# A change to a kernel

A Trainium2 kernel in raw Bass. Each change is traced through the code before it is run; then its result is given, and at the end why.

## The inputs

From the reference program:

~~~python
D_MODEL = 1024
BATCH = 1
SEQ = 256
DEPTH = 2
GRID_W = 64
CTX_LEN = 256
N_MIXERS = 3
EPS = 1e-6
ROPE_BASE = 10000.0
Q_BLOCK = 128
N_MOD = 6
MLA_HEADS = 8
MLA_NOPE = 128
MLA_ROPE = 64
MLA_V = 128
MLA_Q_RANK = 384
MLA_KV_RANK = 256
HG_HEADS = 8
HG_DK = D_MODEL // HG_HEADS
HG_DV = D_MODEL // HG_HEADS
HG_CHUNK = 64
DF_HEADS = 8
DF_DQK = D_MODEL // (2 * DF_HEADS)
DF_DV = 2 * DF_DQK
D_FF = -(-(8 * D_MODEL) // (3 * 256)) * 256
N_MLA = (DEPTH + N_MIXERS - 1) // N_MIXERS
N_HG = (DEPTH + N_MIXERS - 2) // N_MIXERS
N_DF = DEPTH // N_MIXERS
A_HEADS = 8
A_KV_HEADS = 2
A_GROUP = A_HEADS // A_KV_HEADS
A_HEAD_DIM = 64
A_WIDTH = A_HEADS * A_HEAD_DIM
A_KV_WIDTH = A_KV_HEADS * A_HEAD_DIM
A_SCALE = A_HEAD_DIM ** -0.5
ROPE_THETA = 10000.0
ROPE_FREQS = A_HEAD_DIM // 4
B_GROUPS = 4
B_WIDTH = D_MODEL // 2
B_GROUP_DIM = B_WIDTH // B_GROUPS
POOL_WINDOWS = (2, 4, 8, 16)
EVEN_IN = A_WIDTH + 2 * A_KV_WIDTH + B_WIDTH
EVEN_OUT = A_WIDTH + B_WIDTH
C_HEADS = 16
def setup_inputs(seed=0):
    out = dict(first_inputs(seed))
    for name, value in second_inputs(seed + 1).items():
        if name != "x":
            out[name + "_2"] = value
    return out
def setup_inputs(seed=0):
    import zlib
    import numpy as np
    out = dict(_drawn_inputs(seed))
    spreads = {}
    factors = {'norm1_w': 4.713,
     'norm2_w': 5.658,
     'mla_q_norm_w': 8.0,
     'mla_kv_norm_w': 8.0,
     'mla_qn_w': 8.0,
     'mla_qr_w': 8.0,
     'mla_kn_w': 8.0,
     'mla_kr_w': 8.0,
     'hg_o_norm_w': 25.567,
     'a_q_gain_2': 64.0,
     'a_k_gain_2': 63.711,
     'na_rel_bias_2': 27.593,
     'moe_b_group_2': 64.0,
     'moe_b_expert_2': 58.384,
     'ctx_2': 4.573,
     'c_ctx_2': 5.497,
     'ada_b_2': 8.0,
     'norm_mix_g_2': 6.349,
     'norm_ffn_g_2': 8.0,
     'pool_w_2': 4.028,
     'pool_scale_2': 8.0,
     'odd_w_in_2': 3.927,
     'odd_w_out_2': 3.906,
     'moe_w_group_2': 6.681,
     'moe_w_expert_2': 6.608,
     'moe_w1_2': 6.276,
     'moe_w3_2': 5.834,
     'moe_w2_2': 5.814}
    for name, (base, spread) in spreads.items():
        noise = np.random.default_rng([zlib.crc32(name.encode()), seed]).standard_normal(out[name].shape)
        drawn = base * np.exp(spread * noise) if base else spread * noise
        out[name] = jnp.asarray(drawn.astype(out[name].dtype))
    for name, factor in factors.items():
        out[name] = (out[name] * factor).astype(out[name].dtype)
    return out
~~~

## The kernel

This version passes the check below. Parts that the changes do not touch are left out, as marked.

~~~python
import math
from collections import namedtuple
import numpy as np
import concourse.bass as bass
from concourse import mybir
F32 = mybir.dt.float32
I32 = mybir.dt.int32
ALU = mybir.AluOpType
ACT = mybir.ActivationFunctionType
AX = mybir.AxisListType
P = 128
D = 1024
KD = D // P
S = 256
# ... lines 15 to 39 left out
VECS = [("norm1", 2 * KD), ("norm2", 2 * KD), ("mla_q", 3), ("mla_kv", 2), ("mla_qn", 1), ("mla_qr", 1),
        ("mla_kn", 1), ("mla_kr", 1), ("hg_o", 1), ("hg_lb", 4 * KD), ("mix", 2 * KD), ("ffn", 2 * KD),
# ... lines 42 to 48 left out
    at, out = 0, {}
# ... lines 50 to 81 left out
    sign = np.where((np.arange(ROPE) // 16) % 2 == 0, -1.0, 1.0)
    by_row = cos[:ROPE, :S].T.reshape(2, P, ROPE), sin[:ROPE, :S].T.reshape(2, P, ROPE) * sign
    put("cos_rows", by_row[0].transpose(1, 0, 2))
    put("sin_rows", by_row[1].transpose(1, 0, 2))
    masks = np.zeros((2, P, 7, HD))
    q, t = p[:, None] % HD, np.arange(HD)[None, :]
    for l in range(6):
        w = 32 >> l
        same = q // (2 * w) == t // (2 * w)
        masks[0, :, l] = same & ((q // w) % 2 == 0) & ((t // w) % 2 == 1)
        masks[1, :, l] = same & ((q // w) % 2 == 1) & ((t // w) % 2 == 0)
    masks[:, :, 6] = q == t
    put("decay", masks.transpose(1, 0, 2, 3))
    start = np.clip(p % GRID - NA_COLS // 2, 0, GRID - NA_COLS)
    kc = tok % GRID
    inside = (kc[None, :] >= start[:, None]) & (kc[None, :] < start[:, None] + NA_COLS)
    put("near", np.where(inside, 0.0, NEG))
    pools = np.zeros((4, S, S), np.float32)
    for g, w in enumerate(POOLS):
        for t in range(S):
            lo, hi = max(t - w // 2, 0), min(t - w // 2 + w, S)
            pools[g, lo:hi, t] = np.float32(1) / np.float32(hi - lo)
            pools[g, t, t] -= 1
    put("pools", pools.reshape(4, 2, P, S).transpose(2, 0, 1, 3))
    put("slot", np.tile(np.arange(CAP), (P, 1)))
    put("prior", np.tile(np.arange(EPG, 0, -1), (P, 1)))
    put("rounds", np.tile(np.arange(8) * CAP, (P, 1)))
    put("stream", p[:, None] % 32 == np.arange(2)[None, :])
    put("eps", np.full((P, 1), EPS))
    put("token", p[:, None] + P * np.arange(NT)[None, :])
    return c
Boundary = namedtuple("Boundary", "sp pe act dve ready multiplied")
class Signal:
    def __init__(self, nc, name, base=FIRST):
        self.sem = nc.alloc_semaphore(name)
        self.base = base
    def at(self, n):
        return n + self.base
    def passed(self, n):
        self.base += n
class Chain:
    def __init__(self, eng, signal, turn=0, each=0):
        self.eng, self.counts, self.turn, self.each, self.n = eng, signal, turn, each, 0
    def __call__(self, ins):
        self.n += 1
        ins.then_inc(self.counts.sem, 1)
        self.eng.wait_ge(self.counts.sem, self.counts.at(self.turn * self.each + self.n))
def build(nc, io, out):
    act_, dve_, pe_ = nc.scalar, nc.vector, nc.tensor
    def sb(name, shape, dtype=F32):
        return nc.alloc_sbuf_tensor(name, shape, dtype)
    X = sb("X", [P, KD, T])
    A = sb("A", [P, KD, T])
    RING = sb("RING", [P, SLOTS, SLOT])
    BIG = sb("BIG", [P, FB * T])
    WORK = sb("WORK", [P, KD * T])
    MORE = sb("MORE", [P, KD * T])
    RS = sb("RS", [P, 5, T])
    ROOT, SIL = RS[:, 0:3, :], RS[:, 3:5, :]
    MODS = sb("MODS", [P, 4, 48, 2])
    GAIN = sb("GAIN", [P, 2, KD])
    CST = sb("CST", [P, NCON])
    V = sb("V", [P, NVEC])
    CS = sb("CS", [P, 2, KD, 32])
    SMALL = sb("SMALL", [P, 640])
    ROUNDS = sb("ROUNDS", [1, 1], I32)
    INDEX = [sb(f"INDEX{b}", [P, 1], I32) for b in range(2)]
    token_rows = nc.dram_tensor("token_rows", (T, D), F32).ap()
    rows_in = [Signal(nc, f"rows_in{b}", 0) for b in range(2)]
    PB = nc.alloc_psum_tensor("PB", [P, 8, T], F32)
    def con(name):
        return CST[:, CON[name][0]:CON[name][1]]
    def vec(name, a=0, b=None):
        x, y = VEC[name]
        return V[:, x + a:(y if b is None else x + b)]
    IDENT, ONES, PAIR, TURN, TRI = (con(n) for n in ("ident", "ones", "pair", "turn", "tri"))
    COS, SIN = con("cos"), con("sin")
    signals = {}
    def sig(name):
        if name not in signals:
            signals[name] = Signal(nc, name)
        return signals[name]
    loaded = [sig(f"loaded{s}") for s in range(SPOTS)]
    used = [sig(f"used{s}") for s in range(SPOTS)]
    for name in ("inputs_in", "stored", "dve_step", "act_step", "squared", "summed", "rooted", "normed",
                 "rotated", "roped", "mod_summed", "silu_made", "h_made", "drained", "projected",
                 "scored", "peaked", "exped", "shared", "flipped", "turned", "weighted", "carried",
                 "staged", "gated", "forgot", "logged", "summed_up", "decayed", "spread", "levelled",
                 "levels_ready", "kx_flipped", "kx_copied", "state_made", "state_copied", "products",
                 "attended", "read_out", "biased", "bias_in", "pooled", "pool_copied", "mixed",
                 "token_flipped", "token_copied", "routed", "group_exped", "second_exped", "ranked",
                 "rank_in", "picked", "gathered", "indices_made", "indexed", "rows_kept", "index_seen", "expert_silu", "expert_h",
                 "slots_out", "pick_flipped", "pick_copied", "scattered", "added", "rounds_in",
                 "cleared", "absed", "mod_flipped", "inverted", "second_in", "cvec_in", "consts_in", "x_in", "late_in",
                 "silued", "chunk_made", "gained", "latent_made", "latent_squared", "latent_rooted", "latent_normed",
                 "latent_flipped", "latent_copied", "unit_made", "value_copied", "unit_squared", "unit_summed",
                 "unit_rooted", "unit_normed", "unit_flipped", "unit_copied", "side_made", "mod_added",
                 "bounded", "q_made", "queried", "valued", "scanned", "level_exped", "read_in", "masked", "cross_made",
                 "cross_copied", "row_made", "row_kept", "row_squared", "row_summed", "row_rooted", "row_normed", "row_flipped", "row_copied",
                 "gains_in", "wide_in", "wide_silued", "dotted", "product_made", "out_squared", "out_rooted", "out_normed", "out_flipped", "out_copied",
                 "chunk_in0", "chunk_in1", "chunk_in2", "chunk_in3",
                 "xg_copied", "h_flipped", "h_copied", "y_copied", "weighed"):
        sig(name)
    def tile(s, k, n, at=0):
        return RING[:, s, at:at + k * n].rearrange("p (k n) -> p k n", k=k)
    def passed(**counts):
        for name, n in counts.items():
            signals[name].passed(n)
    def half(w):
        return slice(w * S, (w + 1) * S)
    with nc.Block() as block:
        @block.sync
        def _(sp):
            for s in signals.values():
                sp.sem_inc(s.sem, FIRST)
    def ada_of(layer):
        return io["ada_w"][layer] if layer == 0 else io["ada_rows"][layer - 1]
    def ada_bias(layer, at, n):
        x = VEC["ada_b"][0] + 48 * layer
        return V[:, bass.ds(at + x, n)].unsqueeze(2).broadcast_to([P, n, 2])
    def chunk_products(bank, layer, a, w):
        for k in range(4):
            last = pe_.matmul(PB[32 * k:32 * k + 32, bank, :], CS[:, layer // 2, 4 * a + k, :], w[:, k * T:(k + 1) * T],
                              start=a == 0, stop=a == 1)
        return last
    def chunk_flips(bank, at, row):
        for m in range(4):
            last = pe_.matmul(PB[:, bank, at + 2 * m:at + 2 * m + 2], row[:, m * P:(m + 1) * P], con("stream"),
                              start=True, stop=True)
        return last
    def opening(early):
        def spot(n):
            if n < 5:
                return BIG[:, n * SLOT:(n + 1) * SLOT]
            return MORE[:, (n - 5) * SLOT:(n - 4) * SLOT] if n < 7 else RING[:, 5, :]
        late = CON[LATE][0]
        ROW = RS[:, 1:5, :]
        items = [([X[:, k, :] for k in range(KD)], None, None, PB[:, 0, :], ONES, D, P)]
        with nc.Block() as block:
            @block.sync
            def _(sp):
                sp.dma_start(CS[:].rearrange("p a b c -> p (a b c)"), io["cvec"]).then_inc(sig("cvec_in").sem, 16)
                sp.dma_start(CST[:, 0:late], io["consts"]).then_inc(sig("consts_in").sem, 16)
                for w, name in enumerate(("xT", "ctxT")):
                    sp.dma_start(X[:, :, half(w)], io[name].rearrange("p (k t) -> p k t", k=KD)) \
                        .then_inc(sig("x_in").sem, 16)
                for c in range(4):
                    for a in range(2):
                        sp.dma_start(spot(2 * c + a), ada_of(0)[c, a]).then_inc(sig(f"chunk_in{c}").sem, 16)
                sp.dma_start(V[:], io["vecs"]).then_inc(sig("inputs_in").sem, 16)
                early(sp)
                sp.dma_start(CST[:, late:NCON], io["consts_late"]).then_inc(sig("late_in").sem, 16)
            @block.tensor
            def _(pe):
                pe.wait_ge(sig("consts_in").sem, sig("consts_in").at(16))
                for k in range(KD):
                    if k % 2 == 0:
                        pe.wait_ge(sig("squared").sem, sig("squared").at(k // 2 + 1))
                    else:
                        pe.wait_ge(sig("staged").sem, sig("staged").at(k // 2 + 1))
# ... lines 242 to 244 left out
                def turn_over(c):
                    pe.wait_ge(sig("drained").sem, sig("drained").at(c + 1))
# ... lines 247 to 256 left out
            def _(act):
# ... lines 258 to 264 left out
                for c in range(4):
                    act.wait_ge(sig("chunk_made").sem, sig("chunk_made").at(c + 1))
                    act_.activation(ROW[:, c, :], PB[:, 1 + c, :], ACT.Copy).then_inc(sig("drained").sem, 1)
# ... lines 268 to 273 left out
            def _(dve):
# ... lines 275 to 285 left out
                chain(dve_.tensor_tensor(MODS[:, 0, 0:16, :], PB[:, 5, 0:32].rearrange("p (n w) -> p n w", w=2),
                                         vec("ada_b", 0, 16).unsqueeze(2).broadcast_to([P, 16, 2]), ALU.add))
                for w in range(2):
                    last = dve_.scalar_tensor_tensor(
                        out=GAIN[:, w, :], in0=MODS[:, 0, KD:2 * KD, w], scalar=1.0, in1=vec("norm1", 0, KD),
# ... lines 291 to 298 left out
        passed(cvec_in=16, consts_in=16, x_in=32, inputs_in=16, silued=1, squared=KD // 2, staged=KD // 2, summed=1,
               rooted=1, chunk_made=4, drained=4, mod_flipped=4, dve_step=2, spread=KD, gained=1, normed=1,
# ... lines 301 to 312 left out
    def boundary(product, gain, layer, shift, scale, t, free, rest):
        at = {name: signal.base for name, signal in signals.items()}
# ... lines 315 to 318 left out
        if product:
            weights, nk, src, gate_layer, gate, tp = product
# ... lines 321 to 324 left out
        def sp_part(sp):
# ... lines 326 to 328 left out
            if product:
# ... lines 330 to 339 left out
        def pe_part(pe):
# ... lines 341 to 347 left out
            def add_squares(k):
                if product or k % 2 == 0:
                    pe.wait_ge(*of("squared", k + 1 if product else k // 2 + 1))
# ... lines 351 to 355 left out
            if product:
# ... lines 357 to 376 left out
        def act_part(act):
            act_.activation(SMALL[:, 639:640], con("eps"), ACT.Sqrt)
            for k in range(0, KD, 1 if product else 2):
                if product:
                    act.wait_ge(*of("added", k + 1))
# ... lines 382 to 390 left out
        def dve_part(dve):
            if not product:
# ... lines 393 to 400 left out
            if product:
                for m in range(KD):
# ... lines 403 to 407 left out
                    last.then_inc(sig("added").sem, 1)
# ... lines 409 to 419 left out
        def multiplied(eng):
            if product:
                eng.wait_ge(*of("product_made", KD))
        for s in range(2 if product else 0):
# ... lines 424 to 426 left out
        passed(product_made=KD if product else 0, added=KD if product else 0, squared=KD if product else KD // 2,
               staged=0 if product else KD // 2, summed=1, rooted=1, gained=1, inverted=1, spread=KD, normed=KD)
# ... lines 429 to 449 left out
    def feed_forward(join, w13, w2, layer, t, context=False, sides=()):
# ... lines 451 to 457 left out
        with nc.Block() as block:
# ... lines 459 to 477 left out
            def _(pe):
                def turn(i, first):
                    for s in range(2):
                        pe.wait_ge(loaded[s].sem, loaded[s].at(16 * (i + 1)))
                        pe.wait_ge(sig("h_made").sem, sig("h_made").at(2 * i + s - 1))
# ... lines 483 to 494 left out
            def _(act):
# ... lines 496 to 499 left out
                with act.Fori(0, turns) as i:
                    for s in range(2):
                        act.wait_ge(used[s].sem, used[s].at(i + 1))
                        act.wait_ge(sig("h_made").sem, sig("h_made").at(2 * i + s - 1))
                        act_.activation(SIL[:, s, 0:t], PB[:, 2 * s, 0:t], ACT.Silu).then_inc(sig("silu_made").sem, 1)
            @block.vector
            def _(dve):
# ... lines 507 to 531 left out
                with dve.Fori(0, turns) as i:
                    for s in range(2):
                        side_dots(shares[s], i + 1)
                        dve.wait_ge(sig("silu_made").sem, sig("silu_made").at(2 * i + s + 1))
                        dve_.tensor_tensor(hidden[:, 2 * i + s, 0:t], PB[:, 2 * s + 1, 0:t], SIL[:, s, 0:t],
                                           ALU.mult).then_inc(sig("h_made").sem, 1)
# ... lines 538 to 545 left out
        passed(silu_made=FB, h_made=FB, inputs_in=16 if context else 0)
# ... lines 547 to 552 left out
    def own(at, k, n=T):
# ... lines 554 to 623 left out
    def mla(gate_layer):
# ... lines 625 to 647 left out
        row, qr_row = vec("mla_row"), vec("qr_row")
# ... lines 649 to 660 left out
        with nc.Block() as block:
# ... lines 662 to 680 left out
            def _(pe):
# ... lines 682 to 774 left out
                def side_flips(h):
                    pe.wait_ge(sig("drained").sem, sig("drained").at(h + 1))
# ... lines 777 to 787 left out
            def _(act):
# ... lines 789 to 806 left out
                def unit_out(u):
                    g, t, bank = u // NT, u % NT, 4 * (u % 2)
                    heads = slice(4 * g, 4 * g + 4)
                    for n, (dst, gain) in enumerate(((KNT[:, heads, own_rows(t)], vec("mla_kn")),
                                                     (QNT[:, heads, own_rows(t)], vec("mla_qn")),
# ... lines 812 to 833 left out
                for h in range(HEADS):
# ... lines 835 to 853 left out
                    act_.activation(ROW[:, b, :], PB[:, 7, :], ACT.Copy).then_inc(sig("drained").sem, 1)
# ... lines 855 to 954 left out
        passed(latent_made=NT, latent_squared=NT, latent_rooted=NT, latent_normed=NT, latent_flipped=NT, latent_copied=NT,
               unit_made=4 * units, value_copied=units, unit_squared=units, unit_summed=units, unit_rooted=units,
               unit_normed=2 * units, unit_flipped=3 * units, unit_copied=3 * units, scored=2 * n, peaked=2 * n,
               exped=2 * n, shared=2 * n, flipped=2 * n, turned=2 * n, weighted=n, carried=n, drained=n, mod_flipped=n,
# ... lines 959 to 969 left out
    def even_mixer(join, layer):
# ... lines 971 to 990 left out
        with nc.Block() as block:
# ... lines 992 to 997 left out
            def _(pe):
# ... lines 999 to 1059 left out
                def mix(g):
                    pe.wait_ge(sig("pool_copied").sem, sig("pool_copied").at(g + 1))
                    pe_.matmul(PB[:, 7, :], pool_w[:, g, :], MIX, start=True, stop=True).then_inc(sig("projected").sem, 1)
# ... lines 1063 to 1082 left out
            def _(act):
# ... lines 1084 to 1107 left out
                for h in range(heads):
# ... lines 1109 to 1125 left out
                    if h % 2:
                        g = h // 2
                        act.wait_ge(sig("projected").sem, sig("projected").at(g + 1))
                        act_.activation(OT[:, 4 + g, :], PB[:, 7, :], ACT.Copy, scale=vec("pool", g, g + 1)) \
# ... lines 1130 to 1185 left out
        passed(row_made=3 * NT, row_kept=NT, row_squared=NT, row_summed=NT, row_rooted=NT, row_normed=NT, row_flipped=NT,
               row_copied=NT, gains_in=16, bias_in=16, pooled=4, pool_copied=4, projected=4, mixed=4, scored=2 * n, peaked=2 * n,
# ... lines 1188 to 1305 left out
    def hgrn2(join, layer):
# ... lines 1307 to 1331 left out
        lb = vec("hg_lb")
# ... lines 1333 to 1353 left out
        with nc.Block() as block:
# ... lines 1355 to 1498 left out
            def _(act):
# ... lines 1500 to 1537 left out
                def out(h):
                    act.wait_ge(sig("out_flipped").sem, sig("out_flipped").at(h + 1))
                    act_.activation(OTH[:, h, :], PB[:, 7, S:T], ACT.Copy, scale=vec("hg_o")).then_inc(sig("out_copied").sem, 1)
# ... lines 1541 to 1611 left out
                    dve.wait_ge(sig("products").sem, sig("products").at(n + 1))
                    dve.wait_ge(sig("attended").sem, sig("attended").at(n))
                    dve_.tensor_tensor(MP[d][:, :, 0:7 * HD], PB[:, 4:6, 0:7 * HD], masks[:, d, :].unsqueeze(1).broadcast_to([P, 2, 7 * HD]),
                                       ALU.mult).then_inc(sig("masked").sem, 1)
                    dve.wait_ge(sig("masked").sem, sig("masked").at(n + 1))
                    if d == 0:
                        last = dve_.tensor_reduce(MP[1][:, :, 7 * HD:], MP[0].rearrange("p a (l t) -> p a t l", l=7), AX.X, ALU.add)
                    else:
                        for c in range(2):
                            r = slice(c * HD, (c + 1) * HD)
                            last = dve_.tensor_reduce(AT[r, :, r], MP[1][r].rearrange("p a (l t) -> p a t l", l=8), AX.X, ALU.add)
                    last.then_inc(sig("attended").sem, 1)
                for h in range(HEADS):
                    par = h % 2
                    if h:
                        out_norm(h - 1)
                    dve.wait_ge(sig("logged").sem, sig("logged").at(h + 1))
                    for d in range(2):
                        for w in range(2):
                            last = dve_.tensor_tensor_scan(cum(d, 1)[:, w, :], ONES256, LF[:, d, half(w)], 0.0,
                                                           ALU.mult, ALU.add)
                        last.then_inc(sig("scanned").sem, 1)
                    for d in range(2):
                        dve.wait_ge(sig("scanned").sem, sig("scanned").at(2 * h + d + 1))
                        x = cum(d, 1 - d)[:, 0, :]
                        for l in range(LEVELS):
                            w = P >> l
                            mid = x.rearrange("p (b i) -> p b i", i=2 * w)[:, :, w - 1:w].unsqueeze(3) \
                                .broadcast_to([P, P // w, 2, w])
                            last = dve_.tensor_tensor(apart(d, l, w), natural(x, w), mid, ALU.subtract)
                        last.then_inc(sig("levelled").sem, 1)
                    dve.wait_ge(sig("gated").sem, sig("gated").at(h + 1))
                    for d in range(2):
                        dve.wait_ge(sig("exped").sem, sig("exped").at(2 * h + d + 1))
                        if h and d == 0:
                            dve.wait_ge(sig("kx_flipped").sem, sig("kx_flipped").at(h))
                        dve_.tensor_tensor(KX[:, d, :], context_keys(d, par), EX[:, d, 1, :], ALU.mult) \
                            .then_inc(sig("decayed").sem, 1)
                    dve.wait_ge(sig("queried").sem, sig("queried").at(h + 1))
                    for d in range(2):
                        dve_.tensor_tensor(QI[:, d, :], queries(d, par), EX[:, d, 0, :], ALU.mult).then_inc(sig("read_in").sem, 1)
                    for d in range(2):
                        dve.wait_ge(sig("level_exped").sem, sig("level_exped").at(2 * h + d + 1))
                        for l in range(LEVELS):
                            w = P >> l
                            last = dve_.tensor_tensor(natural(QKL[:, d, l, :], w), apart(d, l, w), pairs_of(d, par, w), ALU.mult)
                        last.then_inc(sig("levels_ready").sem, 1)
                    for d in range(2):
                        mask(h, d)
                out_norm(HEADS - 1)
                assert chain.n == HEADS + 1, chain.n
        for s in range(6):
            used[s].passed(HEADS // 2)
            loaded[s].passed(16 * HEADS // 2)
        n = HEADS
        passed(act_step=1, staged=1, bounded=1, forgot=n, gated=n, logged=n, q_made=n, queried=n, valued=n, scanned=2 * n,
               exped=2 * n, levelled=2 * n, level_exped=2 * n, decayed=2 * n, read_in=2 * n, levels_ready=2 * n,
               kx_flipped=n, kx_copied=n, state_made=n, state_copied=n, products=2 * n, masked=2 * n, attended=2 * n,
               cross_made=2 * n, cross_copied=2 * n, summed_up=n, out_squared=n, out_rooted=n, out_normed=n,
               out_flipped=n, out_copied=n, dve_step=n + 1)
        return io["hg_w_o"], KD, lambda i: OTH[:, i, :], layer, 2, S
    ROUTER = SIL[:].rearrange("p a b -> p (a b)")[:, 0:KD * NR]
    def experts_early(moe):
        def early(sp):
            sp.dma_start(ROUTER, io["router"][moe]).then_inc(sig("bias_in").sem, 16)
        return early
    def experts(join, layer, moe, t, by_rows):
        nt, streams = t // P, t // S
        ATK = BIG[:, 0:NT * D].rearrange("p (a n) -> p a n", a=NT)
        o = NT * D
        def take(n):
            nonlocal o
            o += n
            assert o <= FB * T
            return BIG[:, o - n:o]
        XG = BIG[:, 0:2 * D].rearrange("p (b n) -> p b n", b=2)
        ahead = 3 if by_rows else 2
        XGT = take(2 * D).rearrange("p (b k c) -> p b k c", b=2, k=KD)
        HS = take(2 * DE).rearrange("p (j n) -> p j n", j=2)
        HB = take(8 * CAP).rearrange("p (j k c) -> p j k c", j=2, k=4)
        Y2 = take(2 * D).rearrange("p (b n) -> p b n", b=2)
        SWT = take(T)
        SEL = WORK[:, 0:NT * P].rearrange("p (a c) -> p a c", a=NT)
        SELW = WORK[:, NT * P:2 * NT * P].rearrange("p (a c) -> p a c", a=NT)
        W36 = ROUTER.rearrange("p (k n) -> p k n", n=NR)
        free = [2 * NT * P]
        def small(*shape):
            n = int(np.prod(shape))
            a = WORK[:, free[0]:free[0] + n]
            free[0] += n
            if len(shape) == 2:
                return a.rearrange("p (a b) -> p a b", a=shape[0])
            if len(shape) == 3:
                return a.rearrange("p (a b c) -> p a b c", a=shape[0], b=shape[1])
            return a
        LG, GS, G1, GW = small(nt, NR), small(nt, NG), small(nt, NG), small(nt, 1)
        M1, M2, E2 = small(nt, 1), small(nt, 1), small(nt, 1)
        PI, LE, LE2, O1, O2 = small(nt, EPG), small(nt, EPG), small(nt, EPG), small(nt, EPG), small(nt, EPG)
        WIDE, MEM, WT, RK = small(nt, NG, EPG), small(nt, NG, EPG), small(nt, NG, EPG), small(nt, NE + 8)
        CNT, NRF = small(1), small(8)
        EXPO = small(nt, NG)
        router_steps = 34
        weights = io["moe_w"][moe]
        WTF = WT.rearrange("p a g e -> p a (g e)")
        pairs = NE // 2
        turns = pairs // 2
        laps = 4 * PARTS // SPOTS
        def wide(x, shape, axis):
            return x.unsqueeze(axis).broadcast_to([P] + shape)
        def across(x, n):
            return x.broadcast_to([P, nt, n])
        def spot(e, part):
            return (PARTS * e + part) % SPOTS, (PARTS * e + part) // SPOTS
        def spot_tile(s, k, n):
            flat = RING[:, s, :] if s < SLOTS else MORE[:, (s - SLOTS) * SLOT:(s - SLOTS + 1) * SLOT]
            return flat.rearrange("p (k n) -> p k n", k=k)
        def slots_of(j):
            return slice(j * CAP, (j + 1) * CAP)
        with nc.Block() as block:
            def rounds(eng):
                eng.wait_ge(sig("rounds_in").sem, sig("rounds_in").at(1))
                return eng.value_load(ROUNDS[0:1, 0:1], min_val=1, max_val=t // CAP)
            @block.gpsimd
            def _(pool):
                join.multiplied(pool)
                nc.gpsimd.memset(Y2[:, 1, :], 0.0).then_inc(sig("cleared").sem, 1)
                nc.gpsimd.memset(SWT, 0.0).then_inc(sig("cleared").sem, 1)
                if by_rows:
                    def fetch(g, b):
                        pool.wait_ge(sig("indexed").sem, sig("indexed").at(g + 1))
                        pool.sem_inc(sig("index_seen").sem, 1)
                        nc.gpsimd.indirect_dma_start(XG[:, b, :], None, token_rows,
                                                     bass.IndirectOffsetOnAxis(INDEX[b][:], 0)).then_inc(rows_in[b].sem, 16)
                    pool.wait_ge(sig("rows_kept").sem, sig("rows_kept").at(16 * nt))
                    fetch(0, 0)
                    fetch(1, 1)
# ... lines 1748 to 1752 left out
            def _(sp):
                join.sp(sp)
                if by_rows:
# ... lines 1756 to 1758 left out
                every = sp.alloc_register(f"every{moe}")
                sp.reg_mov(every, 1)
                with sp.Fori(0, every) as r:
# ... lines 1762 to 1768 left out
                    sp.wait_ge(sig("rounds_in").sem, sig("rounds_in").at(1))
                    sp.reg_load(every, ROUNDS[0:1, 0:1])
            @block.tensor
            def _(pe):
# ... lines 1773 to 1780 left out
                last.then_inc(sig("projected").sem, 1)
# ... lines 1782 to 1797 left out
                def gather(g, c, b, use):
                    if by_rows:
                        pe.wait_ge(rows_in[b].sem, rows_in[b].at(16 * (use + 1)))
# ... lines 1801 to 1809 left out
                def indices(g):
                    pe.wait_ge(sig("picked").sem, sig("picked").at(g + 1))
                    pe.wait_ge(sig("indexed").sem, sig("indexed").at(g))
                    pe.wait_ge(sig("pick_copied").sem, sig("pick_copied").at(g - 2))
# ... lines 1814 to 1847 left out
                def scatter(g, b, c):
                    pe.wait_ge(sig("y_copied").sem, sig("y_copied").at(2 * g))
                    pe.wait_ge(sig("pick_copied").sem, sig("pick_copied").at(g))
                    for m in range(4 * c, 4 * c + 4):
                        pe.wait_ge(sig("added").sem, sig("added").at(KD * g + m - 1))
                        pe_.matmul(PB[:, 6 + m % 2, 0:t], Y2[:, b, m * P:(m + 1) * P], SWT[:, 0:t], start=True, stop=True) \
                            .then_inc(sig("scattered").sem, 1)
                pe.wait_ge(sig("cleared").sem, sig("cleared").at(2))
                pe.wait_ge(sig("token_copied").sem, sig("token_copied").at(nt))
                if by_rows:
# ... lines 1858 to 1862 left out
                with pe.Fori(0, every) as r, pe.Fori(0, turns) as i:
                    turn = turns * r + i
                    for b in range(2):
                        g = 2 * turn + b
                        if by_rows:
# ... lines 1868 to 1877 left out
                        if by_rows:
# ... lines 1879 to 1882 left out
                        last.then_inc(sig("pick_flipped").sem, 1)
# ... lines 1884 to 1887 left out
            def _(act):
# ... lines 1889 to 1919 left out
                with act.Fori(0, every) as r, act.Fori(0, turns) as i:
                    turn = turns * r + i
                    for b in range(2):
# ... lines 1923 to 1930 left out
                        act.wait_ge(sig("pick_flipped").sem, sig("pick_flipped").at(g + 1))
                        act_.activation(SWT[:, 0:t], PB[:, 3, 0:t], ACT.Copy).then_inc(sig("pick_copied").sem, 1)
                        y_out(turn, b, 2 * b + 1)
            @block.vector
            def _(dve):
                join.dve(dve)
                c = Chain(dve, sig("dve_step"))
                dve.wait_ge(sig("projected").sem, sig("projected").at(1))
                bias = vec("moe_b", moe * NR, (moe + 1) * NR).unsqueeze(1).broadcast_to([P, nt, NR])
# ... lines 1940 to 1979 left out
                dve_.tensor_copy(ROUNDS[:], CNT[0:1]).then_inc(sig("rounds_in").sem, 1)
# ... lines 1981 to 1992 left out
                def index(g, b, use):
                    dve.wait_ge(sig("indices_made").sem, sig("indices_made").at(g + 1))
                    dve.wait_ge(rows_in[b].sem, rows_in[b].at(16 * use))
                    dve.wait_ge(sig("gathered").sem, sig("gathered").at(2 * g - 2))
                    dve_.tensor_scalar(INDEX[b][:], PB[:, 3, T - 2:T - 1], 0.25, None, ALU.add) \
                        .then_inc(sig("indexed").sem, 1)
                def multiply(n, j):
                    dve.wait_ge(sig("expert_silu").sem, sig("expert_silu").at(n + 1))
                    dve_.tensor_tensor(HS[0:CAP, j, :], HS[CAP:P, j, :], PB[CAP:P, 0, :], ALU.mult) \
                        .then_inc(sig("expert_h").sem, 1)
                def add(g, k):
                    for m in range(4 * k, 4 * k + 4):
                        dve.wait_ge(sig("scattered").sem, sig("scattered").at(KD * g + m + 1))
                        for w in range(streams):
                            last = dve_.scalar_tensor_tensor(
                                out=X[:, m, half(w)], in0=PB[:, 6 + m % 2, half(w)], scalar=piece(2 + moe, 5, m, w),
                                in1=X[:, m, half(w)], op0=ALU.mult, op1=ALU.add)
                        last.then_inc(sig("added").sem, 1)
                pick(0)
                if by_rows:
                    index(0, 0, 0)
                    pick(1)
                    index(1, 1, 0)
                    pick(2)
                else:
                    dve.wait_ge(sig("gathered").sem, sig("gathered").at(2))
                    pick(1)
                every = rounds(dve)
                with dve.Fori(0, every) as r:
                    with dve.Fori(0, turns) as i:
                        for b in range(2):
                            p = 2 * i + b
                            g = pairs * r + p
                            multiply(2 * g, 0)
                            if by_rows:
                                index(g + 2, b, turns * r + i + 1)
                            add(g, 0)
                            dve.wait_ge(sig("pick_flipped").sem, sig("pick_flipped").at(g))
                            for j in range(2):
                                e = bass.ds(2 * p + j, 1)
                                for a in range(nt):
                                    last = dve_.tensor_scalar(SELW[:, a, slots_of(j)], con("slot"), RK[:, a, e],
                                                              WTF[:, a, e], ALU.is_equal, ALU.mult)
                            last.then_inc(sig("weighed").sem, 1)
                            multiply(2 * g + 1, 1)
                            add(g, 1)
                            if not by_rows:
                                dve.wait_ge(sig("gathered").sem, sig("gathered").at(2 * g + 4))
                            pick(p + ahead)
                    dve.wait_ge(sig("picked").sem, sig("picked").at(pairs * r + pairs + ahead))
                    dve.wait_ge(sig("weighed").sem, sig("weighed").at(pairs * r + pairs))
                    dve_.tensor_scalar(RK, RK, -float(CAP), None, ALU.add).then_inc(sig("rank_in").sem, 1)
                    dve.wait_ge(sig("rank_in").sem, sig("rank_in").at(r + 2))
                for k in range(2):
                    add(every * pairs, k)
        passed(bias_in=16, projected=1, token_flipped=nt, token_copied=nt, routed=1, ranked=1, peaked=1,
               group_exped=1, second_in=1, second_exped=1, dve_step=router_steps, rounds_in=1, cleared=2,
               rows_kept=16 * nt if by_rows else 0)
        counted = used + loaded + [sig(n) for n in ("picked", "gathered", "indices_made", "indexed", "index_seen", "xg_copied",
                                                    "expert_silu", "expert_h", "h_flipped", "h_copied", "y_copied",
                                                    "weighed", "pick_flipped", "pick_copied", "scattered", "added",
                                                    "rank_in")]
        with nc.Block() as block:
            @block.sync
            def _(sp):
# ... lines 2058 to 2063 stand in the diff
        with nc.Block() as block:
            @block.sync
            def _(sp):
                for k in range(0, KD, 2):
                    sp.wait_ge(sig("spread").sem, sig("spread").at(k + 2))
                    sp.dma_start(out.rearrange("(k p) t -> p k t", p=P)[:, k:k + 2], A[:, k:k + 2, 0:S]) \
                        .then_inc(sig("stored").sem, 16)
                sp.wait_ge(sig("stored").sem, sig("stored").at(16 * KD // 2))
            @block.scalar
            def _(act):
                act_.activation(SMALL[:, 639:640], con("eps"), ACT.Sqrt)
                for k in range(0, KD, 2):
                    act_.activation(WORK[:, k * T:k * T + S], X[:, k, 0:S], ACT.Square).then_inc(sig("squared").sem, 1)
                act.wait_ge(sig("summed").sem, sig("summed").at(1))
                act_.activation(ROOT[:, 0, 0:S], PB[:, 0, 0:S], ACT.Sqrt, bias=con("eps"), scale=1.0 / D) \
                    .then_inc(sig("rooted").sem, 1)
            @block.tensor
            def _(pe):
                for k in range(KD):
                    if k % 2 == 0:
                        pe.wait_ge(sig("squared").sem, sig("squared").at(k // 2 + 1))
                    else:
                        pe.wait_ge(sig("staged").sem, sig("staged").at(k // 2 + 1))
                    last = pe_.matmul(PB[:, 0, 0:S], ONES, WORK[:, k * T:k * T + S], start=k == 0, stop=k == KD - 1)
                last.then_inc(sig("summed").sem, 1)
            @block.vector
            def _(dve):
                for k in range(1, KD, 2):
                    dve_.tensor_tensor(WORK[:, k * T:k * T + S], X[:, k, 0:S], X[:, k, 0:S], ALU.mult) \
                        .then_inc(sig("staged").sem, 1)
                dve.wait_ge(sig("rooted").sem, sig("rooted").at(1))
                dve_.reciprocal(ROOT[:, 0, 0:S], ROOT[:, 0, 0:S]).then_inc(sig("inverted").sem, 1)
                dve.wait_ge(sig("inverted").sem, sig("inverted").at(1))
                for k in range(KD):
                    dve_.scalar_tensor_tensor(out=A[:, k, 0:S], in0=X[:, k, 0:S], scalar=vec("final", k, k + 1),
                                              in1=ROOT[:, 0, 0:S], op0=ALU.mult, op1=ALU.mult).then_inc(sig("spread").sem, 1)
        passed(squared=KD // 2, staged=KD // 2, summed=1, rooted=1, inverted=1, spread=KD, stored=16 * KD // 2)
    def nothing(sp):
        pass
    w13, w2 = io["ffn_w13"], io["ffn_w2"]
    opening(mla_early)
    product = mla(0)
    product = feed_forward(boundary(product, vec("norm2", 0, KD), 0, 3, 4, T, feed_free((1, 2)), feed_rest(w13[0], (1, 2))),
                           w13[0], w2[0], 0, T, sides=(1, 2))
    product = hgrn2(boundary(product, vec("norm1", KD, 2 * KD), 1, 0, 1, T, hgrn2_head(1), hgrn2_head(0)), 1)
    product = feed_forward(boundary(product, vec("norm2", KD, 2 * KD), 1, 3, 4, S, feed_free((3,)),
                                    feed_rest(w13[1], (3,), True)), w13[1], w2[1], 1, S, True, sides=(3,))
# ... lines 2111 to 2117 stand in the diff
    for m, name in enumerate(("moe_w1_2", "moe_w3_2")):
        cut = i[name].reshape(2, NE, 2, 4, P, DE).transpose(0, 1, 2, 4, 3, 5)
        w[:, :, m:4:2] = cut.reshape(2, NE, 2, P, SLOT)
    cut = i["moe_w2_2"].reshape(2, NE, 2, 2, P, D).transpose(0, 1, 2, 4, 3, 5)
    w[:, :, 4:6] = cut.reshape(2, NE, 2, P, SLOT)
    return w
def layouts(i):
    def blocks(a):
        return np.ascontiguousarray(a.reshape(-1, P).T)
    def rows(a):
        return a.reshape(-1, P, a.shape[1]).transpose(1, 0, 2).reshape(P, -1)
    def strips(a, n):
        return np.stack([rows(a[:, c:c + n]) for c in range(0, a.shape[1], n)])
    def row_pairs(a):
        return np.stack([rows(a[c:c + 2 * P]) for c in range(0, a.shape[0], 2 * P)])
    def modulators(a):
        return np.stack([[[rows(w[h * DE:(h + 1) * DE, c:c + T]) for h in range(2)] for c in range(0, 6 * D, T)]
                         for w in a])
    def twice(a):
        return np.ascontiguousarray(np.tile(a.reshape(-1, HD), (1, 2)).T)
    def everywhere(a):
        return np.ascontiguousarray(np.tile(a.reshape(1, -1), (P, 1)))
    vecs = {
        "norm1": blocks(i["norm1_w"]), "norm2": blocks(i["norm2_w"]), "mla_q": blocks(i["mla_q_norm_w"]),
        "mla_kv": blocks(i["mla_kv_norm_w"]), "mla_qn": blocks(i["mla_qn_w"]), "mla_qr": twice(i["mla_qr_w"]),
        "mla_kn": blocks(i["mla_kn_w"]), "mla_kr": twice(i["mla_kr_w"]), "hg_o": blocks(i["hg_o_norm_w"]),
        "hg_lb": blocks(i["hg_lb_logits"]), "mix": blocks(i["norm_mix_g_2"]), "ffn": blocks(i["norm_ffn_g_2"]),
        "a_q": twice(i["a_q_gain_2"]), "a_k": twice(i["a_k_gain_2"]), "pool": blocks(i["pool_scale_2"]),
        "final": blocks(i["final_g_2"]), "ada_b": np.concatenate([blocks(i["ada_b"]), blocks(i["ada_b_2"])], axis=1),
        "mla_row": everywhere(np.concatenate([i["mla_q_norm_w"], i["mla_kv_norm_w"], i["mla_kr_w"]], axis=1)),
        "qr_row": everywhere(i["mla_qr_w"]),
        "moe_b": everywhere(np.concatenate([i["moe_b_group_2"], i["moe_b_expert_2"]], axis=1)),
    }
    pair = [np.stack([i["c"][0], i["c_ctx"]]), np.stack([i["c_2"][0], i["c_ctx_2"]])]
    padded = np.concatenate([np.stack(pair), np.zeros((2, 30, D), np.float32)], axis=1)
    tok = np.arange(S)
    row = tok[None, :] // GRID - tok[:, None] // GRID + NA_ROWS - 1
    col = np.clip(tok[None, :] % GRID - tok[:, None] % GRID + NA_COLS - 1, 0, 2 * NA_COLS - 2)
    bias = i["na_rel_bias_2"][0][:, row, col]
    given = {
        "xT": rows(i["x"][0].T), "ctxT": rows(i["ctx"][0].T), "ctxT_2": rows(i["ctx_2"][0].T),
        "vecs": np.concatenate([vecs[n] for n, _ in VECS], axis=1),
        "cvec": padded.reshape(2, 32, KD, P).transpose(3, 0, 2, 1).reshape(P, -1),
        "router": np.concatenate([i["moe_w_group_2"], i["moe_w_expert_2"]], axis=2)
        .reshape(2, KD, P, NR).transpose(0, 2, 1, 3).reshape(2, P, KD * NR),
        "moe_w": experts_laid_out(i),
        "bias": bias.reshape(KD, 4, P, S).transpose(0, 2, 1, 3).reshape(KD, P, 4 * S),
        "consts": constants()[:, :CON[LATE][0]], "consts_late": constants()[:, CON[LATE][0]:],
    }
    given["ada_w"] = modulators(i["ada_w"][0:1])
    given["ada_rows"] = np.stack([w.T.reshape(12, 2, 2, P, D).transpose(0, 1, 3, 2, 4).reshape(12, 2, P, 2 * D)
                                  for w in (i["ada_w"][1], i["ada_w_2"][0], i["ada_w_2"][1])])
    given["cwide"] = np.stack([everywhere(np.stack(x)) for x in pair])
    given["ffn_w13"] = np.stack([np.concatenate([strips(w1, P), strips(w3, P)], axis=2)
                                 for w1, w3 in zip(i["ffn_w1"], i["ffn_w3"])])
    given["ffn_w2"] = np.stack([row_pairs(w) for w in i["ffn_w2"]])
    for n in ("mla_w_o", "hg_w_o", "even_w_out_2", "odd_w_out_2"):
        given[n] = row_pairs(i[n][0])
    given["mla_w_in"] = rows(i["mla_w_in"][0])
    uq, ukv = i["mla_w_uq"][0].reshape(QR, HEADS, P + ROPE), i["mla_w_ukv"][0].reshape(KVR, HEADS, 2 * P)
    given["mla_w_heads"] = np.stack([np.concatenate([rows(w.reshape(w.shape[0], -1)) for w in (
        ukv[:, 4 * g:4 * g + 4, P:], ukv[:, 4 * g:4 * g + 4, :P], uq[:, 4 * g:4 * g + 4, :P], uq[:, 4 * g:4 * g + 4, P:])],
        axis=1) for g in range(2)])
    hg = i["hg_w_in"][0].reshape(D, 5, HEADS, P)
# ... lines 2182 to 2201 left out
~~~

## The check

Each version is built for the chip and then run in the instruction-level simulator with its race detector on. The run must end, and the outputs must be finite and agree with the reference within bounds. A version can fail by a data race, a semaphore race, a deadlock, NaN or inf, wrong values, a read of memory that it has not written, or a refusal by the build. The simulator fills memory that was never written with NaN and refuses most reads of bytes that still belong to an earlier tile.

## Change 1, to the kernel above

~~~diff
--- before.py
+++ after.py
@@ -2058,6 +2058,9 @@
                 for s in counted:
                     sp.sem_clear(s.sem)
                     sp.sem_inc(s.sem, FIRST)
+                if by_rows:
+                    for s in rows_in:
+                        sp.sem_clear(s.sem)
         for s in counted:
             s.base = FIRST
     def final_norm():
@@ -2111,7 +2114,7 @@
     product = even_mixer(boundary(product, vec("mix", 0, KD), 2, 0, 1, T, even_free, even_rest), 2)
     experts(boundary(product, vec("ffn", 0, KD), 2, 3, 4, T, nothing, experts_early(0)), 2, 0, T, True)
     product = odd_mixer(boundary(None, vec("mix", KD, 2 * KD), 3, 0, 1, T, nothing, odd_early), 3)
-    experts(boundary(product, vec("ffn", KD, 2 * KD), 3, 3, 4, S, nothing, experts_early(1)), 3, 1, S, False)
+    experts(boundary(product, vec("ffn", KD, 2 * KD), 3, 3, 4, S, nothing, experts_early(1)), 3, 1, S, True)
     final_norm()
 def experts_laid_out(i):
     w = np.empty((2, NE, PARTS, P, SLOT), np.float32)
~~~

### Trace

1. Hunk 1 adds, under `if by_rows`, `sp.sem_clear(s.sem)` for both `rows_in` semaphores, in the sync block that already clears `counted`. Hunk 2 turns the second `experts` call (layer 3, moe 1, t=256, nt=2, streams=1) from `by_rows=False` to `True`. It brings in `token_rows`, `INDEX`, `XG`, PSUM bank 3 column T-2, `rows_kept`, `indexed`, `index_seen`, and `ahead=3`.

2. Do counts and bases agree after the clear? `rows_in` is built with base 0 and is not in `signals`, so the opening `sem_inc(s.sem, FIRST)` never touches it. Call 1 waits `rows_in[b].at(16 * use)`, with 0 at use 0. After the clear the value is 0 and the base still 0. Call 2's gather 0 waits 16, reached only by its own first fetch, and `index(2, 0, 1)` waits 16 too. Without the clear, call 1's total would have satisfied these early. Clearing without adding FIRST matches base 0.

3. Other row-path semaphores. `indexed`, `index_seen`, `indices_made`, `gathered` and `picked` are in `counted`: cleared and raised to FIRST. `rows_kept` is not, but `passed(rows_kept=16*nt)` moves its base by 64 after call 1; call 2 waits 32 more for two stores, and `pool.wait_ge(... at(16 * nt))` uses the current nt. The store loop is left out; its count for nt=2 is not visible.

4. Is the clear ordered with waits and increments? DVE's and PE's waits sit in the preceding Block, the clear in a new one, as for `counted`. Increments come from Pool DMAs. With N = every*pairs, DVE's last index is `index(N+1, 1, turns*every)`, which waits only for fetch N-1. If the loop fetches one row set per index, fetches N and N+1 are tails. The end of the Pool body and the PE loop are left out, so an explicit wait there cannot be seen. An unlanded tail would make the clear unordered with an increment: a real suspicion.

5. Evidence on that tail from printed lines: XG is `BIG[:, 0:2 * D]`, so fetch N+1 writes floats 1024..2047. The old second call filled ATK for two tiles, also BIG floats 0..2047, and counts `token_copied=nt` on that path too. An unfinished fetch would overlap those bytes there. That version is clean under the race detector, which supports the tail being complete before later blocks. It does not prove completion precisely before the clear, so some risk stays.

6. DRAM: call 2 stores 256 rows into `token_rows` (512 rows). Call 1's reads of it are the same fetches as in step 5. Call 2's own reads wait for `rows_kept`, which requires full DMA completion, as the Trainium skill's DMA page says is needed for a dependent DMA. Indices come from tokens 0..255 or zero for empty slots, all written in call 2. The +0.25 still converts to the integer.

7. XG against ATK inside call 2: with nt=2, XG covers all the ATK that is filled. The first fetch follows the stores' completion, and those follow `token_copied`. Later readers take XG on this path. XGT, HS, HB, Y2 and SWT start at `o = NT * D`, beyond both.

8. PSUM bank 3: SWT flips occupy columns 0:256 now, while the index uses column 510. The accesses are guarded as before: `indices(g)` waits `indexed.at(g)` and `pick_copied.at(g - 2)`; DVE waits `indices_made.at(g + 1)`. These guards do not contain t. Bank ordering in left-out PE lines was exercised at t=512.

9. Look-ahead trips: start picks 0, 1, 2 with indexes 0, 1. Trip g=0 indexes 2 with use 1 and picks 3; a middle trip g=5, b=1 indexes 7 with use 3. On the last, pick(pairs+2) reads RK columns up to NE+5, inside `NE + 8`. DVE's round end waits `picked` pairs*r+pairs+3, agreeing. The non-row wait `gathered.at(2)` disappears with its branch; `index` waits `gathered.at(2 * g - 2)` instead.

10. Space and legality: WORK small arrays halve with nt; BIG is laid out the same. INDEX is int32 [P,1] in SBUF, the Pool DMA is indirect SWDGE, and Pool touches no PSUM. `join.multiplied(pool)` is already in both calls.

11. Weighing: counts, bases, index range and buffers fit the shorter call. The riskiest new access is clearing `rows_in` near the tail fetches; the old call's ATK writes over the same BIG bytes support their completion. A semaphore race is the leading alternative, but a pass is expected.

Verdict before the run: it passes the check (chance of passing: 69 in 100).

### Result

The version failed with a semaphore race.

~~~text
SemaphoreRace: Pool (I-10413) drains, which waits for semaphore $100 rows_in0 to reach 288, the software DGE's count for the DMAs it queued on it, but the semaphore is at 144 after being decremented or cleared without a dma_reset: on hardware Pool is still waiting (dma_reset the semaphore before clearing it).
~~~

## Trying a fix

The message concerns `rows_in0`: Pool's drain wants 288, the software DGE's total, while the semaphore holds 144. Each `fetch` adds 16, so these are 18 queued fetches against nine since a clear. Nine likely belong to each call; the fetch loop is left out. The added `sp.sem_clear(s.sem)` over `rows_in`, after the first call's Block, zeroed the semaphore but not the DGE's count, so 288 is never reached. Turning the second call to `True` is sound. That call still needs counters starting at 0, as its waits use base 0. A fixed `passed` cannot supply them, because the number of fetches depends on the runtime value `every`. A pair of semaphores per `moe`, allocated once and never cleared, keeps both counts equal, for `rows_in1` as well.

~~~diff
--- before.py
+++ after.py
@@ -148,5 +148,5 @@
     INDEX = [sb(f"INDEX{b}", [P, 1], I32) for b in range(2)]
     token_rows = nc.dram_tensor("token_rows", (T, D), F32).ap()
-    rows_in = [Signal(nc, f"rows_in{b}", 0) for b in range(2)]
+    row_signals = [[Signal(nc, f"rows_in{m}_{b}", 0) for b in range(2)] for m in range(2)]
     PB = nc.alloc_psum_tensor("PB", [P, 8, T], F32)
     def con(name):
@@ -1677,4 +1677,5 @@
         return early
     def experts(join, layer, moe, t, by_rows):
+        rows_in = row_signals[moe]
         nt, streams = t // P, t // S
         ATK = BIG[:, 0:NT * D].rearrange("p (a n) -> p a n", a=NT)
@@ -2059,7 +2060,4 @@
                     sp.sem_clear(s.sem)
                     sp.sem_inc(s.sem, FIRST)
-                if by_rows:
-                    for s in rows_in:
-                        sp.sem_clear(s.sem)
         for s in counted:
             s.base = FIRST
~~~

Neither pair is cleared any more, so each drain should find the count that the software DGE queued, and the second call's `at(16 * use)` waits start from a fresh 0 with base 0. Pool, PE and DVE all take the pair of their own `moe`. The new cost is two more semaphores of the 256 on the core, of which some are reserved, with well over a hundred already allocated. Left-out uses of `rows_in` outside `experts`, or a t=256 fault hidden behind the drain, also remain possible; a pass is more likely. Chance of passing: 80 in 100.

The patched version passed the check.

The patched version passed, though it was not run on a chip. The patch cures the fault: no printed line clears a `rows_in` semaphore now, and the second call keeps `True`. It adds no wait and gives up two more semaphores. The even split of nine fetches per call leaned on the left-out fetch loop, and the cure does not need it. No other printed clear touches a semaphore that a Pool-queue DMA is shown to raise.

## Why change 1 failed

The deciding rule comes from the message: a semaphore that the software DGE counts on needs a `dma_reset` before it is cleared if a later Pool drain waits for that count. Before the change only the first `experts` call had `by_rows=True`, and `counted` left `rows_in` out, so these semaphores were used once and never cleared. The message says that on hardware Pool would still be waiting, so a chip would hang.

The trace in hindsight. Step 2 holds for the kernel's own waits but stopped there, step 4 fell short, and step 11's "counts, bases, index range and buffers fit" is false for the count that the software DGE keeps. Step 2 closed with "Clearing without adding FIRST matches base 0", which compares the semaphore only with the kernel's own waits. It assumed that nothing else keeps a count. Step 4 noted that the increments "come from Pool DMAs", yet asked only whether a tail fetch could land after the clear.

The printed code showed a difference. Every printed increment on a `counted` semaphore in `experts` is put on a compute instruction or is a `sem_inc`, while `rows_in` is fed by `nc.gpsimd.indirect_dma_start`. (`loaded`, also in `counted`, is waited on in 16s elsewhere, so DMAs likely raise it, but the lines that do so in `experts` are left out.) Copying the treatment of `counted` to `rows_in` was therefore not safe by likeness, and no `dma_reset` stands beside the added clear.

Step 5's inference about the tail did not decide the run. The message reports a stale count, not an unlanded DMA. Step 6's "zero for empty slots" was stated without a line that shows it. Step 10's "WORK small arrays halve with nt" is not true of `CNT` and `NRF`, whose sizes are fixed, but none of the arrays grows. The patched version kept the second call on the row path and passed, so the doubts about its shorter length did not decide it either.

To carry over. When a change clears or decrements a semaphore that Pool-queue (software DGE) DMAs increment, look for a `dma_reset` before it, and compare the total queued over the whole kernel with the value left, not only the waits with their base. Separate semaphores for each use avoid the clear.
